# A change to a kernel

A Trainium2 kernel in raw Bass. Each change is traced through the code before it is run; then its result is given, and at the end why.

## The inputs

From the reference program:

~~~python
D_MODEL = 1024
BATCH = 1
SEQ = 512
DEPTH = 1
HEAD_DIM = 64
N_Q_HEADS = D_MODEL // HEAD_DIM
N_KV_HEADS = N_Q_HEADS // 4
D_CONV = D_MODEL
CONV_WIDTH = 3
WINDOW = 128
BLOCK = 128
D_FF = ((8 * D_MODEL // 3 + 127) // 128) * 128
EPS = 1e-6
SPLITS = [D_CONV, D_CONV, D_CONV,
          N_Q_HEADS * HEAD_DIM, N_KV_HEADS * HEAD_DIM, N_KV_HEADS * HEAD_DIM,
          D_MODEL, D_MODEL]
D_IN = sum(SPLITS)
kernel_name = "hybrid_gated_conv_swa_encoder_block"
_drawn_inputs = setup_inputs
def setup_inputs(seed: int = 0) -> dict:
    key = jax.random.key(seed)
    ks = jax.random.split(key, 16)
    nrm = jax.random.normal
    f32 = jnp.float32
    L, D = DEPTH, D_MODEL
    return {
        "x": nrm(ks[0], (BATCH, SEQ, D), f32),
        "c": nrm(ks[1], (BATCH, D), f32),
        "w_ada": nrm(ks[2], (L, D, 6 * D), f32) * (0.5 * D ** -0.5),
        "b_ada": nrm(ks[3], (L, 6 * D), f32) * 0.01,
        "norm1_gain": 1.0 + 0.02 * nrm(ks[4], (L, D), f32),
        "w_in": nrm(ks[5], (L, D, D_IN), f32) * D ** -0.5,
        "conv_w": nrm(ks[6], (L, CONV_WIDTH, D_CONV), f32) * CONV_WIDTH ** -0.5,
        "q_gain": 1.0 + 0.02 * nrm(ks[7], (L, HEAD_DIM), f32),
        "k_gain": 1.0 + 0.02 * nrm(ks[8], (L, HEAD_DIM), f32),
        "sink": 0.5 * nrm(ks[9], (L, N_Q_HEADS), f32),
        "w_o": nrm(ks[10], (L, D, D), f32) * D ** -0.5,
        "norm2_gain": 1.0 + 0.02 * nrm(ks[11], (L, D), f32),
        "w_up": nrm(ks[12], (L, D, 2 * D_FF), f32) * D ** -0.5,
        "ffn_conv_w": nrm(ks[13], (L, CONV_WIDTH, D_FF), f32) * CONV_WIDTH ** -0.5,
        "ffn_conv_b": 0.01 * nrm(ks[14], (L, D_FF), f32),
        "w_down": nrm(ks[15], (L, D_FF, D), f32) * D_FF ** -0.5,
    }
def setup_inputs(seed=0):
    import zlib
    import numpy as np
    out = dict(_drawn_inputs(seed))
    spreads = {}
    factors = {'b_ada': 4.606,
     'norm1_gain': 7.692,
     'q_gain': 200.0,
     'k_gain': 200.0,
     'sink': 8.0,
     'norm2_gain': 64.0,
     'ffn_conv_b': 200.0}
    for name, (base, spread) in spreads.items():
        noise = np.random.default_rng([zlib.crc32(name.encode()), seed]).standard_normal(out[name].shape)
        drawn = base * np.exp(spread * noise) if base else spread * noise
        out[name] = __import__('jax').numpy.asarray(drawn.astype(out[name].dtype))
    for name, factor in factors.items():
        out[name] = (out[name] * factor).astype(out[name].dtype)
    return out
~~~

## The kernel

This version passes the check below. Parts that the changes do not touch are left out, as marked.

~~~python
import concourse.bass as bass
from concourse import mybir
from contextlib import ExitStack
import numpy as np
class Tally:
    def __init__(self, eng, sem):
        self.eng, self.sem, self.n, self.turn = eng, sem, 0, 0
    def enter(self, i, per):
        self.start, self.per, self.turn = self.n, per, i * per
    def leave(self, turns):
        assert self.n - self.start == self.per, (self.n - self.start, self.per)
        self.n, self.turn = self.start + turns * self.per, 0
# ... lines 13 to 18 left out
def encoder_block(nc, x, c, w_ada, b_ada, norm1_gain, w_in, conv_w, q_gain, k_gain, sink, w_o,
# ... lines 20 to 22 left out
    MUL, ADD, SUB, MAX = ALU.mult, ALU.add, ALU.subtract, ALU.max
    P = 128
    S, D = x.shape[1], x.shape[2]
    KT = D // P
    NB = S // P
    HD = q_gain.shape[1]
    H = D // HD
    KV = H // 4
    HG = H // KV
    FF = w_down.shape[1]
    FT = FF // P
    PC = 2 * P
    EPS = 1e-6
    BAND = 3 * P
    MASKED = -1e35
    GELU_C, GELU_S = 0.044715, float(np.sqrt(2 / np.pi))
    RS = 1.0 / np.sqrt(HD)
    COL_B, COL_C, COL_U, COL_Q = 0, D, 2 * D, 3 * D
    COL_K = 4 * D
    COL_V = COL_K + KV * HD
    COL_GA = COL_V + KV * HD
    COL_GB = COL_GA + D
# ... lines 45 to 47 left out
    P_WO = P_MIX + NM * KV
    P_UP = P_WO + D // PC
    P_DOWN = P_UP + 2 * (FF // PC)
    CH = [8, 8, FT - 16]
    P_END = P_DOWN + len(CH) * (D // PC)
# ... lines 53 to 67 left out
    with ctx:
# ... lines 69 to 72 left out
        h_hi = sb("h_hi", [P, KT, S], f32r)
        h_lo = sb("h_lo", [P, KT, S], f32r)
        xT = sb("xT", [P, KT, S])
# ... lines 76 to 80 left out
        amp = sb("amp", [P, 2, KT])
# ... lines 82 to 86 left out
        st = sb("st", [P, 8, 16])
        sm = sb("sm", [P, 7, NB, HG])
        a_buf = sb("a_buf", [P, 2, S])
        b_buf = sb("b_buf", [P, 2, S])
# ... lines 91 to 94 left out
        x_nat = sb("x_nat", [P, NB, D], into=start)
        hT = sb("hT", [P, KT, S], into=start)
        ada0 = sb("ada0", [P, RING, 2, D // 2], into=start)
        acc0 = sb("acc0", [P, 2, 2, D // 2], into=start)
# ... lines 99 to 102 left out
        k_st = sb("k_st", [P, 2, KV, S], f32r, into=mixer)
        v_nat = sb("v_nat", [P, NB, KV * HD], into=mixer)
# ... lines 105 to 110 left out
        ada = sb("ada", [P, 2, D], into=mixer)
        acc = sb("acc", [P, D], into=mixer)
        mixer.close()
        k_nat = prob[:, 0, :, :].rearrange("p h j -> p (h j)")[:, 0:NB * KV * HD]
        k_sq = prob[:, 1, :, :].rearrange("p h j -> p (h j)")[:, 0:NB * KV * HD]
# ... lines 116 to 120 left out
        def hb(k):
            return (a_buf, y_buf)[k % 4 // 2][:, k % 2, :]
        par_rows = w_raw[:, 1, :, :].rearrange("p k n -> p (k n)")
        bank = [ctx.enter_context(nc.psum_tensor(f"bank{i}", [P, S], fp32)) for i in range(8)]
        SC, TB, OB, MB = (2, 3), (4, 5), 6, 7
# ... lines 126 to 128 left out
        ada0_in = [sem(f"ada0_in{k}") for k in range(RING)]
        ada_in = [sem(f"ada_in{k}") for k in range(2)]
        w_in_slot = [sem(f"w_loaded{s}") for s in range(2)]
        out_dma = [sem(f"out_stored{s}") for s in range(2)]
        const_done = sem("const_done")
        dist_done = sem("dist_done")
        bias_done = sem("bias_done")
        hi_ready = sem("hi_ready")
        lo_ready = sem("lo_ready")
        units_done = sem("units_done")
        par_t, par_c = sem("par_transposed"), sem("par_copied")
        c_t, c_th = sem("c_transposed"), sem("c_tanh")
        x_sq = sem("x_squared")
        xd_done, xr_done = sem("x_diag"), sem("x_rstd_spread")
        r_copy, xr_pool = sem("x_rstd_copied"), sem("x_normed_by_pool")
        cb_done, pe_ada, mod_read, amp_done = sem("c_spread"), sem("ada_used_by_pe"), sem("mod_read"), sem("amp_done")
        xt_done, xt_out = sem("x_transposed"), sem("xt_copied")
        gemv_done, mod_done = sem("gemv_done"), sem("mod_summed")
        h_lo_pool = sem("h_low_by_pool")
        h_f, h_h, h_ready = sem("h_float"), sem("h_high"), sem("h_ready")
        var_ready, root_ready = sem("var_ready"), sem("root_ready")
        kn_ready, kt_done, kh_done, kl_done = sem("k_normed"), sem("k_transposed"), sem("k_high"), sem("k_low")
        g_act, g_dve = sem("drained_by_act"), sem("drained_by_dve")
        score_free, t_free, o_free, m_free = sem("score_free"), sem("t_free"), sem("o_free"), sem("m_free")
        mix_free = sem("mix_free")
        q_sq, q_hi, q_lo = sem("q_squared"), sem("q_high"), sem("q_low")
        ssq_done, s_done, t_done, pt_h, pv_done = (sem("q_sums"), sem("scores"), sem("p_transposed"),
                                                   sem("pt_high"), sem("pv"))
        v_staged, shift_ready, exp_done, p_ready = sem("v_staged"), sem("shift_ready"), sem("exp_done"), sem("p_ready")
        ma_done = sem("branch_a_gated")
        out_low = sem("outputs_of_low_values")
        m_hi, m_lo, m_lo_dve = sem("merged_high"), sem("merged_low"), sem("merged_low_last")
        x2_done, x2_sq, sum_done, ss_done, diag_done, r_done = (sem("x2"), sem("x2_squared"), sem("x2_summed"),
                                                                sem("norm2_sums"), sem("diag"), sem("rstd_spread"))
        wo_half, x2_half, sq_half, sum_half = (sem("wo_half"), sem("x2_half"), sem("x2_half_squared"),
                                               sem("x2_half_summed"))
        t2_done, h2_h, h2_ready = sem("h2_scaled"), sem("h2_high"), sem("h2_ready")
        a_free, b_free = sem("act_drained_ffn"), sem("dve_drained_ffn")
        conv_done, f_sq, z_done, f_th = sem("ffn_conv"), sem("ffn_squared"), sem("gelu_arg"), sem("gelu_tanh")
        ffn_tiles = sem("ffn_tiles")
        yt_done = sem("y_transposed")
        act_done, dve_done, pool_done = sem("act_steps"), sem("dve_steps"), sem("pool_steps")
        HS = S // 2
# ... lines 172 to 177 stand in the diff
        NT = 10
        STEPS, STEPS_UP = 36, 8
        block = ctx.enter_context(nc.Block())
        @block.sync
        def _(sp):
            def load(i, per, n, src):
                if n >= 2:
                    sp.wait_ge(lo_ready, at(i, 2 * per, 2 * n - 2))
                sp.dma_start(w_raw[:, n % 2, 0:src.shape[1], :], src).then_inc(w_in_slot[n % 2], 16)
            def parameters():
                rows = KT
                for src, n in ((b_ada, 6 * KT), (norm1_gain, KT), (norm2_gain, KT), (conv_w[0], 3 * KT)):
                    sp.dma_start(par_rows[rows:rows + n, 0:P],
                                 src.rearrange("a (f p) -> (a f) p", p=P)).then_inc(par_in, 16)
                    rows += n
                for r, src in enumerate((q_gain, k_gain)):
                    for a in range(2):
                        sp.dma_start(par_rows[rows + r:rows + r + 1, a * HD:(a + 1) * HD], src).then_inc(par_in, 16)
                sp.dma_start(par_rows[0:3 * FT, P:2 * P],
                             ffn_conv_w[0].rearrange("a (f p) -> (a f) p", p=P)).then_inc(par_in, 16)
                sp.dma_start(par_rows[3 * FT:4 * FT, P:2 * P],
                             ffn_conv_b.rearrange("a (f p) -> (a f) p", p=P)).then_inc(par_in, 16)
                sp.dma_start(sink_b[:, :], sink.to_broadcast([P, H])).then_inc(sink_in, 16)
            sp.dma_start(par_rows[0:KT, 0:P], c.rearrange("a (f p) -> (a f) p", p=P)).then_inc(c_in, 16)
            for b in range(NB):
                sp.dma_start(x_nat[:, b, :], x[0, b * P:(b + 1) * P, :]).then_inc(x_in[b], 16)
            for n in range(2 * KT):
                a, k = n // KT, n % KT
                m = n - RING
                if m in PE_ADA:
                    sp.wait_ge(pe_ada, PE_ADA.index(m) + 1)
                elif m >= 0:
                    sp.wait_ge(gemv_done, DVE_ADA.index(m) + 1)
                sp.dma_start(ada0[:, n % RING],
                             w_ada[0, k * P:(k + 1) * P, 0:2 * D].rearrange("p (s n) -> p s n", s=2)[
                                 :, :, a * (D // 2):(a + 1) * (D // 2)]).then_inc(ada0_in[n % RING], 16)
                if n == 3:
                    parameters()
                if n == 5:
                    load(None, 0, 0, wi[:, :, COL_K:COL_K + PC])
            sp.wait_ge(par_t, 2)
            load(None, 0, 1, wi[:, :, COL_V:COL_V + PC])
            with sp.Fori(1, KV + 1) as g1:
                g = g1 - 1
                for n in range(NM):
                    load(g, NM, P_MIX + n, wi[:, :, bass.ds(g1 * PC + (MIX[n] - PC), PC)])
                    for k in ([], [], [0, 1, 2, 3], [4, 5], [6, 7], [])[n]:
                        sp.wait_ge(gemv_done, g * KT + (G0 + k - 1))
                        sp.dma_start(ada[:, k % 2, :],
                                     w_ada[0, k * P:(k + 1) * P, bass.ds(g1 * D + D, D)]).then_inc(ada_in[k % 2], 16)
            for n in range(D // PC):
# ... lines 229 to 239 left out
        def _(pool):
            steps = Tally(pool, pool_done)
            def low(i, per, n):
                for u in range(2):
                    pool.wait_ge(hi_ready, at(i, 2 * per, 2 * n + u + 1))
# ... lines 245 to 258 left out
            for k in range(HT, KT):
                pool.wait_ge(xt_out, k + 1)
                pool.tensor_tensor(hT[:, k, :], xT[:, k, :], b_buf[:, 0, :], MUL).then_inc(xr_pool, 1)
            low(None, 0, 0)
            for k in range(1, HT):
                pool.wait_ge(h_h, k + 1)
                pool.wait_ge(h_f, k + 1)
                pool.tensor_tensor(h_lo[:, k, :], hb(k), h_hi[:, k, :], SUB).then_inc(h_lo_pool, 1)
# ... lines 267 to 272 left out
            with pool.Fori(0, KV) as g:
# ... lines 274 to 280 left out
            for k in range(KT - 2):
                pool.wait_ge(m_hi, k + 1)
                pool.tensor_tensor(h_lo[:, k, :], merged[:, k, :], h_hi[:, k, :], SUB).then_inc(m_lo, 1)
# ... lines 284 to 291 left out
        def _(act):
            steps = Tally(act, act_done)
            def high(i, per, n, units=(0, 1)):
                act.wait_ge(w_in_slot[n % 2], at(i, 16 * per // 2, 16 * (n // 2) + 16))
                if n >= 2:
                    act.wait_ge(units_done, at(i, 2 * per, 2 * n - 2))
# ... lines 298 to 301 left out
            act.activation(c_act[:, 1, :], bank[5][:, 0:KT], ACT.Tanh, scale=0.5).then_inc(c_th, 1)
            def table_of_roots():
                act.activation(st[:, 7, 0:1], ones[:, 0:1], ACT.Sqrt)
            act.wait_ge(const_done, 2)
            table_of_roots()
            for b in range(NB):
                act.wait_ge(x_in[b], 16)
                act.activation(hT[:, 2 * b:2 * b + 2, :].rearrange("p k n -> p (k n)"), x_nat[:, b, :], ACT.Square,
                               accum_out=st[:, 0, b:b + 1]).then_inc(x_sq, 1)
            roots = 0
            def root(i, per, n, cols, src, dst):
                act.wait_ge(var_ready, at(i, per, n + 1))
                act.activation(st[:, dst, 0:cols], st[:, src, 0:cols], ACT.Sqrt).then_inc(root_ready, 1)
            root(None, 0, 0, NB, 1, 2)
            for m in range(KT):
                act.wait_ge(xt_done, m + 1)
                act.activation(xT[:, m, :], bank[m % 4][:, :], ACT.Copy).then_inc(xt_out, 1)
                if m == 3:
                    act.wait_ge(xr_done, 1)
                    act.activation(b_buf[:, 0, :], bank[4][:, :], ACT.Copy).then_inc(r_copy, 1)
# ... lines 322 to 325 left out
            for k in range(KT):
# ... lines 327 to 329 left out
                act.activation(h_hi[:, k, :], hT[:, k, :], ACT.Identity, bias=mod[:, k:k + 1],
                               scale=amp[:, 0, k:k + 1]).then_inc(h_h, 1)
# ... lines 332 to 337 left out
            root(None, 0, 1, NB * KV, 1, 2)
            act.wait_ge(units_done, 4)
            act.activation(v_nat[:, 2, :], bank[6][:, 0:PC], ACT.Copy).then_inc(o_free, 1)
            for j in range(KV):
# ... lines 342 to 346 left out
            with act.Fori(0, KV) as g:
# ... lines 348 to 358 left out
                def squares(u):
                    act.wait_ge(ssq_done, g * 2 + (u + 1))
                    act.activation(b_buf[:, u, :], bank[TB[u]][:, :], ACT.Square).then_inc(q_sq, 1)
                def conv_c(u):
                    unit(2 + u)
                    act.activation(a_buf[:, u, :], bank[u][:, :], ACT.Copy).then_inc(g_act, 1)
# ... lines 365 to 382 left out
                def gate(n):
# ... lines 384 to 386 left out
                    act.activation(b_buf[:, n % 2, :], bank[n % 2][:, :], ACT.Tanh, scale=0.5).then_inc(g_act, 1)
# ... lines 388 to 397 left out
                exps(0)
                turned_high(TS[0])
                exps(1)
                high(g, NM, P_MIX + 4)
                heads_low(0)
                turned_high(TS[1])
                exps(2)
                high(g, NM, P_MIX + 5)
                heads_low(1)
                gate(8)
                turned_high(TS[2][:2])
                exps(3)
                turned_high(TS[2][2:])
                gate(9)
                high(g, NM, P_MIX + 6)
                heads_low(2)
                turned_high(TS[3])
                gate(10)
                heads_low(3)
                gate(11)
            act.wait_ge(units_done, 2 * P_WO)
            for k in range(KT):
                act.wait_ge(mix_free, k + 3)
                act.activation(h_hi[:, k, :], merged[:, k, :], ACT.Copy).then_inc(m_hi, 1)
            table_of_roots()
            for n in range(D // PC):
                high(None, 0, P_WO + n + 1)
                for f in (2 * n, 2 * n + 1):
                    if f >= KT - 2:
                        continue
                    if f in (4, 5):
                        act.wait_ge(b_free, f - 3)
                    else:
                        act.wait_ge(x2_done, f + 1)
                    if f >= 2:
                        act.wait_ge(sum_done, max(f - 2, 1))
                    act.activation(b_buf[:, f % 2, :], xT[:, f, :],
                                   ACT.Square).then_inc(a_free if f in (2, 3) else x2_sq, 1)
            def square_half(i):
                c, f, _ = WO_HALVES[i]
                act.wait_ge(x2_half, i + 1)
                act.wait_ge(sum_done, f - 2)
                act.activation(b_buf[:, f % 2, half(c)], xT[:, f, half(c)], ACT.Square).then_inc(sq_half, 1)
# ... lines 441 to 447 stand in the diff
            root(None, 0, 2 + KV, 2, 1, 2)
# ... lines 449 to 455 stand in the diff
            with act.Fori(0, FF // PC) as j:
                U = 2 * P_UP
                for u in range(2):
                    act.wait_ge(units_done, j * 4 + (U + u + 1))
                    act.activation(pad[u][:, 1:S + 1], bank[2 + u][:, :], ACT.Copy).then_inc(a_free, 1)
                high(j, 2, P_UP + 2)
                for u in range(2):
                    act.wait_ge(conv_done, j * 2 + (u + 1))
                    act.activation(b_buf[:, u, :], a_buf[:, u, :], ACT.Square).then_inc(f_sq, 1)
                for u in range(2):
                    act.wait_ge(z_done, j * 2 + (u + 1))
                    act.activation(b_buf[:, u, :], b_buf[:, u, :], ACT.Tanh,
                                   scale=GELU_C * GELU_S).then_inc(f_th, 1)
                high(j, 2, P_UP + 3)
            def store(q):
                stage = stages[q % 2]
                if q >= 2:
                    act.wait_ge(out_dma[q % 2], 16)
                for u in range(2):
                    act.wait_ge(yt_done, 2 * q + u + 1)
                    act.activation(stage[:, :, u * P:(u + 1) * P],
                                   bank[4 + 2 * (q % 2) + u][:, :].rearrange("p (b n) -> p b n", b=NB),
                                   ACT.Copy).then_inc(a_free, 1)
                act.wait_ge(a_free, 2 + 2 * FF // PC + 2 * q + 2)
                act.dma_start(out_v[:, :, q * PC:(q + 1) * PC], stage).then_inc(out_dma[q % 2], 16)
            stages = [b_buf[:, :, :].rearrange("p u s -> p (u s)").rearrange("p (b n) -> p b n", b=NB),
                      pad_f[:, 0:2 * S].rearrange("p (b n) -> p b n", b=NB)]
            for n in range(P_DOWN, P_END):
                if n + 2 < P_END:
                    high(None, 0, n + 2)
                if n == P_DOWN + 4:
                    store(0)
                if n == P_DOWN + 6:
                    store(1)
                if n == P_DOWN + 10:
                    store(2)
            store(3)
            for s in range(2):
                act.wait_ge(out_dma[s], 32)
        @block.tensor
        def _(pe):
            def three(dst, w_h, w_l, rhs_hi, rhs_lo, first, last):
                pe.matmul(dst, w_h, rhs_hi, start=first, stop=False)
                pe.matmul(dst, w_h, rhs_lo, start=False, stop=False)
                return pe.matmul(dst, w_l, rhs_hi, start=False, stop=last)
# ... lines 501 to 532 left out
            def token_major(n, ks):
                for k in ks:
# ... lines 535 to 538 left out
                    for b in range(NB):
                        dst = bank[4 * n + b][:, 0:PC].rearrange("p (u n) -> p u n", u=2)
                        t = slice(b * P, (b + 1) * P)
                        mm = three(dst, h_hi[:, k, t], h_lo[:, k, t], w_hi[:, n, :, k, :], w_lo[:, n, :, k, :],
# ... lines 543 to 561 left out
            with pe.Fori(0, KV) as g:
# ... lines 563 to 568 left out
                def unit_half(n, a):
                    s, u = (n // 2) % 2, n % 2
                    for k in range(4 * a, 4 * a + 4):
                        mm = three(bank[u][:, :], w_hi[:, s, u, k, :], w_lo[:, s, u, k, :],
                                   h_hi[:, k, :], h_lo[:, k, :], k == 0, k == KT - 1)
# ... lines 574 to 582 left out
                def scores(b, hs):
                    j0, j1 = max(b - 1, 0) * P, min(b + 2, NB) * P
                    for h in hs:
                        pe.wait_ge(q_lo, g * HG + (h + 1))
                        pe.wait_ge(score_free, g * (NB * HG) + (b * HG + h + 1))
                        dst = bank[SC[h % 2]][:, 0:j1 - j0]
                        for p in range(2):
                            mm = pe.matmul(dst, q_st[:, h, b * P:(b + 1) * P],
# ... lines 591 to 637 left out
                            values(b, 2)
                    for b in range(NB):
                        if slot == SCORE_SLOT[b]:
                            scores(b, (0, 1))
                        if slot == SCORE_SLOT[b] + 1:
                            scores(b, (2, 3))
                    if slot in (13, 17):
                        ada_turn((slot - 13) // 4)
                    if slot % 2 == 0:
                        unit_waits(slot // 2)
                    unit_half(slot // 2, slot % 2)
            def tile_k(n, u, k, dst, rhs, k_off, first, last):
                return three(bank[dst][:, :], w_hi[:, n % 2, u, k, :], w_lo[:, n % 2, u, k, :],
                             rhs[0][:, k_off + k, :], rhs[1][:, k_off + k, :], first, last)
            def arriving(i, per, n, banks, rhs, arrival):
                pe.wait_ge(lo_ready, at(i, 2 * per, 2 * n + 2))
                for k in range(KT):
                    pe.wait_ge(*arrival(k))
                    for u in range(2):
                        mm = tile_k(n, u, k, banks[u], rhs, 0, k == 0, k == KT - 1)
                        if k == KT - 1:
                            mm.then_inc(units_done, 1)
            def pair(i, per, n, banks, rhs, kn=8, k_off=0, first=True, last=True):
                for u in range(2):
                    pe.wait_ge(lo_ready, at(i, 2 * per, 2 * n + u + 1))
                    for k in range(kn):
                        mm = tile_k(n, u, k, banks[u], rhs, k_off, first and k == 0, last and k == kn - 1)
                    mm.then_inc(units_done, 1)
            arriving(None, 0, P_WO, (0, 1), (h_hi, h_lo),
                     lambda k: (m_lo, k + 1) if k < KT - 2 else (m_lo_dve, k + 3 - KT))
            pe.wait_ge(m_free, 2 * KV + 1)
            for n in range(1, D // PC - 1):
                pair(None, 0, P_WO + n, (2 * n, 2 * n + 1), (h_hi, h_lo))
            def tile_half(n, u, k, dst, c, first, last):
                return three(bank[dst][:, half(c)], w_hi[:, n % 2, u, k, :], w_lo[:, n % 2, u, k, :],
                             h_hi[:, k, half(c)], h_lo[:, k, half(c)], first, last)
            def sum_turn(c):
                pe.wait_ge(sum_half, 2 * c + 2)
                for b in range(2):
                    mm = pe.transpose(bank[6 + c][:, b * P:(b + 1) * P],
                                      y_buf[:, 0, c * HS + b * P:c * HS + (b + 1) * P], ident[:, :])
                mm.then_inc(ss_done, 1)
            def spread(c):
# ... lines 681 to 688 stand in the diff
                mm.then_inc(units_done if c else wo_half, 1)
# ... lines 690 to 695 stand in the diff
                for k in range(KT):
                    pe.wait_ge(h2_ready, c * KT + k + 1)
                    for u in range(2):
# ... lines 699 to 707 stand in the diff
                pair(j, 2, P_UP + 1, (4, 5), (h_hi, h_lo))
                pe.wait_ge(a_free, j * 2 + 4)
                pair(j, 2, P_UP + 2, (2, 3), (h_hi, h_lo))
            pe.wait_ge(b_free, 2 * (FF // PC))
            pair(None, 0, P_DOWN - 1, (4, 5), (h_hi, h_lo))
            with pe.Fori(0, 2) as i:
                def turn_out(q):
                    for u in range(2):
                        pe.wait_ge(ffn_tiles, i * 4 + (FT + 2 * q + u + 1))
                        pe.wait_ge(a_free, i * 4 + (2 + FT - 2 + 2 * q))
                        for b in range(NB):
                            mm = pe.transpose(bank[4 + 2 * q + u][:, b * P:(b + 1) * P],
                                              (a_buf, y_buf)[q][:, u, b * P:(b + 1) * P], ident[:, :])
                        mm.then_inc(yt_done, 1)
                for q in range(2):
                    for cc in range(3):
                        if cc == 0:
                            pe.wait_ge(ffn_tiles, i * 4 + (FT - 2 + 2 * q))
                        if cc == 2:
                            pe.wait_ge(ffn_tiles, FT)
                        pair(i, 6, P_DOWN + 3 * q + cc, (2 * q, 2 * q + 1), (g_hi, g_lo), kn=CH[cc], k_off=8 * cc,
                             first=cc == 0, last=cc == 2)
                        if q == 1 and cc == 0:
                            turn_out(0)
                turn_out(1)
        @block.vector
# ... lines 734 to 741 stand in the diff
                steps.link(dve.tensor_tensor(t, t, r, MUL))
                steps.link(dve.scalar_tensor_tensor(dst, t, 1.5 * fold, r, ADD, MUL))
            for u in range(2):
                dve.memset(pad_f[:, u * (S + 2):(u + 1) * (S + 2)], 0.0).then_inc(mix_free, 1)
            dve.wait_ge(const_done, 3)
            steps.link(dve.tensor_scalar(a_buf[:, 0, 0:BAND], ndist[:, :], -1.0, None, MUL))
            dve.tensor_tensor(ndist[:, :], ndist[:, :], a_buf[:, 0, 0:BAND], ALU.min).then_inc(dist_done, 1)
            dve.wait_ge(c_th, 1)
            steps.link(dve.scalar_tensor_tensor(c_act[:, 0, :], c_act[:, 1, :], 1.0, bank[5][:, 0:KT], ADD, MUL))
            steps.link(dve.tensor_scalar(c_act[:, 0, :], c_act[:, 0, :], 0.5, None, MUL))
            dve.tensor_scalar(c_b[:, :], ones[:, :], c_act[:, 0, 0:1], 1.0 / P, MUL, MUL).then_inc(cb_done, 1)
            dve.wait_ge(x_sq, NB)
            rsqrt(None, 0, 0, NB, st[:, 0, 0:NB], 1.0 / D, st[:, 5, 0:NB])
            for b in range(NB):
                dve.tensor_scalar(y_buf[:, 1, b * P:(b + 1) * P], ident[:, :], st[:, 5, b:b + 1], None,
                                  MUL).then_inc(xd_done, 1)
            def gemv0(n):
                a, k = n // KT, n % KT
                i = DVE_ADA.index(n)
                dve.wait_ge(ada0_in[n % RING], 16 * (n // RING) + 16)
                if n == 0:
                    dve.tensor_scalar(acc0[:, a], ada0[:, 0], c_act[:, 0, 0:1], None, MUL).then_inc(gemv_done, 1)
                elif n - 1 in PE_ADA:
                    dve.wait_ge(pe_ada, 1)
                    for s in range(2):
                        dve.scalar_tensor_tensor(acc0[:, a, s], ada0[:, n % RING, s], c_act[:, 0, k:k + 1],
                                                 bank[6 + s][:, :], MUL, ADD).then_inc((mod_read, gemv_done)[s], 1)
                else:
                    if n - 2 in PE_ADA:
                        dve.wait_ge(mod_read, 1)
                    dve.wait_ge(gemv_done, i)
                    dve.scalar_tensor_tensor(acc0[:, a], ada0[:, n % RING], c_act[:, 0, k:k + 1], acc0[:, a],
                                             MUL, ADD).then_inc(gemv_done, 1)
            def normed(k):
                dve.wait_ge(xt_out, k + 1)
                dve.wait_ge(r_copy, 1)
                steps.inc(dve.tensor_tensor(hT[:, k, :], xT[:, k, :], b_buf[:, 0, :], MUL))
            def mods(a):
                for s in range(2):
                    dve.wait_ge(mod_done, 2 * a + s + 1)
                    steps.inc(dve.tensor_reduce(mod[:, s * KT + a * HT:s * KT + (a + 1) * HT],
                                                bank[4 + s][:, :].rearrange("p (f n) -> p f n", n=P), AX.X, ADD))
                dve.wait_ge(dve_done, steps.n)
# ... lines 785 to 787 left out
                steps.link(dve.tensor_tensor(m2, m2, b2, ADD))
                dve.scalar_tensor_tensor(amp[:, 0, a * HT:(a + 1) * HT], mod[:, KT + a * HT:KT + (a + 1) * HT], 1.0,
                                         par[:, PA_G1 + a * HT:PA_G1 + (a + 1) * HT], ADD, MUL).then_inc(amp_done, 1)
                dve.wait_ge(amp_done, a + 1)
            def modulated(k):
# ... lines 793 to 798 left out
                dve.tensor_scalar(hb(k), hT[:, k, :], amp[:, 0, k:k + 1], mod[:, k:k + 1], MUL, ADD).then_inc(h_f, 1)
            def h_low(k):
                dve.wait_ge(h_f, k + 1)
                dve.wait_ge(h_h, k + 1)
                dve.tensor_tensor(h_lo[:, k, :], hb(k), h_hi[:, k, :], SUB).then_inc(h_ready, 1)
# ... lines 804 to 826 left out
            steps.link(dve.tensor_reduce(st[:, 0, :], k_sq.rearrange("p (a d) -> p a d", d=HD), AX.X, ADD))
            rsqrt(None, 0, 1, NB * KV, st[:, 0, 0:NB * KV], 1.0 / HD, st[:, 6, :])
            dve.tensor_tensor(k_nat.rearrange("p (a d) -> p a d", d=HD), k_nat.rearrange("p (a d) -> p a d", d=HD),
                              st[:, 6, :].unsqueeze(2).to_broadcast([P, NB * KV, HD]), MUL).then_inc(kn_ready, 1)
# ... lines 831 to 838 left out
            for j in range(KV):
# ... lines 840 to 847 left out
            dve.wait_ge(kl_done, 2 * KV)
            dve.wait_ge(sink_in, 16)
            with dve.Fori(0, KV) as g:
                steps.enter(g, STEPS)
                def gemv(k):
# ... lines 853 to 855 left out
                    else:
                        dve.wait_ge(gemv_done, g * KT + (G0 + k))
                        ins = dve.scalar_tensor_tensor(acc[:, :], ada[:, k % 2, :], c_act[:, 0, k:k + 1], acc[:, :],
                                                       MUL, ADD)
# ... lines 860 to 870 left out
                def query_sums(u):
                    dve.wait_ge(q_sq, g * 2 + (u + 1))
                    steps.link(dve.tensor_reduce(st[:, 0, :].rearrange("p (b h) -> p b h", b=NB)[:, :, 2 * u:2 * u + 2],
                                                 b_buf[:, u, :].rearrange("p (b h d) -> p b h d", b=NB, h=2),
                                                 AX.X, ADD))
                def query_norm():
                    rsqrt(g, 1, 2, NB * HG, st[:, 0, :], 1.0 / HD, sm[:, 6, :, :].rearrange("p b h -> p (b h)"), RS)
                def ada_sums(a):
                    dve.wait_ge(mod_done, g * 2 + (4 + a + 1))
                    dve.tensor_reduce(st[:, 7, a * HT:(a + 1) * HT],
                                      bank[MB][:, :].rearrange("p (f n) -> p f n", n=P), AX.X, ADD).then_inc(m_free, 1)
                def take(b, hs):
                    w = P * len(TS[b])
                    c0 = P if b == 0 else 0
                    for h in hs:
# ... lines 886 to 888 left out
                        dve.scalar_tensor_tensor(prob[:, b % 2, h, 0:w], bank[SC[h % 2]][:, 0:w], sm[:, 6, b, h:h + 1],
                                                 bias[:, h, c0:c0 + w], MUL, ADD).then_inc(score_free, 1)
                def shift(b):
# ... lines 892 to 896 left out
                    dve.tensor_tensor(sm[:, 2, b, :], sm[:, 1, b, :], sink_b[:, bass.ds(g * HG, HG)],
                                      ADD).then_inc(shift_ready, 1)
                def normalise(b):
                    w = P * len(TS[b])
                    dve.wait_ge(exp_done, g * (NB * (HG + 1)) + (b + 1) * (HG + 1))
                    steps.link(dve.tensor_tensor(sm[:, 5, b, :], sm[:, 3, b, :], sm[:, 4, b, :], ADD))
# ... lines 903 to 911 left out
                def heads_out(b):
                    dve.wait_ge(out_low, g * (2 * NB) + (2 * b + 2))
                    for o in range(2):
                        dst = y_buf[o * HD:(o + 1) * HD, :, b * P:(b + 1) * P]
                        dve.tensor_tensor(dst, bank[OB][0:HD, :].rearrange("p (u o q) -> p u o q", u=2, o=2)[:, :, o, :],
                                          dst, ADD).then_inc(o_free, 1)
                def conv_in(u):
                    dve.wait_ge(units_done, g * (2 * NM) + (2 * P_MIX + 4 + u + 1))
                    dve.wait_ge(g_act, g * 8 + (NB + 3 + u))
                    dve.tensor_tensor(pad[u][:, 1:S + 1], bank[u][:, :], a_buf[:, u, :], MUL).then_inc(g_dve, 1)
                def taps(u):
# ... lines 923 to 925 left out
                    steps.link(dve.tensor_scalar(a_buf[:, u, :], pad[u][:, 0:S], w(0), None, MUL))
                    for tap in (1, 2):
                        steps.link(dve.scalar_tensor_tensor(a_buf[:, u, :], pad[u][:, tap:tap + S], w(tap),
                                                            a_buf[:, u, :], MUL, ADD))
                def conv_out(u):
                    dve.wait_ge(units_done, g * (2 * NM) + (2 * P_MIX + 6 + u + 1))
                    dve.scalar_tensor_tensor(a_buf[:, u, :], bank[u][:, :], 0.5, a_buf[:, u, :],
                                             MUL, MUL).then_inc(g_dve, 1)
                def gate_a(u):
                    dve.wait_ge(g_dve, g * 4 + (u + 3))
                    dve.wait_ge(g_act, g * 8 + (NB + 5 + u))
                    dve.scalar_tensor_tensor(a_buf[:, u, :], b_buf[:, u, :], 1.0, a_buf[:, u, :],
                                             ADD, MUL).then_inc(ma_done, 1)
                def merge(u):
                    dve.wait_ge(g_act, g * 8 + (NB + 7 + u))
                    dve.wait_ge(ma_done, g * 2 + (u + 1))
                    steps.link(dve.scalar_tensor_tensor(b_buf[:, u, :], b_buf[:, u, :], 1.0, y_buf[:, u, :], ADD, MUL))
                    dve.scalar_tensor_tensor(merged[:, bass.ds(g * 2 + u, 1), :].rearrange("p a n -> p (a n)"),
                                             b_buf[:, u, :], 0.5, a_buf[:, u, :], MUL, ADD).then_inc(mix_free, 1)
# ... lines 945 to 992 left out
                turned_low(TS[3])
                heads_out(3)
                dve.wait_ge(m_free, g * 2 + 3)
                steps.link(dve.tensor_tensor(mod[:, bass.ds(g * KT + 2 * KT, KT)], st[:, 7, 0:KT],
                                             par[:, bass.ds(g * KT + (PA_B + 2 * KT), KT)], ADD))
                dve.wait_ge(o_free, g * (2 * NB) + (2 * NB + 1))
                merge(0)
                merge(1)
                steps.leave(KV)
            steps.link(dve.scalar_tensor_tensor(amp[:, 1, :], mod[:, 4 * KT:5 * KT], 1.0, par[:, PA_G2:PA_G2 + KT],
                                                ADD, MUL))
            for k in range(KT - 2, KT):
                dve.wait_ge(m_hi, k + 1)
                dve.tensor_tensor(h_lo[:, k, :], merged[:, k, :], h_hi[:, k, :], SUB).then_inc(m_lo_dve, 1)
            for f in range(KT - 1):
                if f < KT - 2:
                    dve.wait_ge(units_done, 2 * P_WO + f + 1)
                    dve.scalar_tensor_tensor(xT[:, f, :], bank[f][:, :], mod[:, 2 * KT + f:2 * KT + f + 1],
                                             xT[:, f, :], MUL, ADD).then_inc(b_free if f in (4, 5) else x2_done, 1)
                if f >= 1:
                    g_ = f - 1
                    if g_ in (2, 3):
                        dve.wait_ge(a_free, g_ - 1)
                    else:
                        dve.wait_ge(x2_sq, g_ + 1 if g_ < 2 else g_ - 1)
                    square_add(dve, g_, sum_done, y_buf, b_buf, ADD)
            def residual_half(i):
                c, f, src = WO_HALVES[i]
                if c == 0:
                    dve.wait_ge(wo_half, i + 1)
                else:
                    dve.wait_ge(units_done, 2 * P_WO + f + 1)
                dve.scalar_tensor_tensor(xT[:, f, half(c)], bank[src][:, half(c)], mod[:, 2 * KT + f:2 * KT + f + 1],
                                         xT[:, f, half(c)], MUL, ADD).then_inc(x2_half, 1)
            def sum_of(i):
                c, f, _ = WO_HALVES[i]
                dve.wait_ge(sq_half, i + 1)
                if f == KT - 2:
                    dve.wait_ge(sum_done, KT - 3)
                else:
                    dve.wait_ge(sum_half, i)
                dve.tensor_tensor(y_buf[:, 0, half(c)], y_buf[:, 0, half(c)], b_buf[:, f % 2, half(c)],
                                  ADD).then_inc(sum_half, 1)
            def factors(c):
# ... lines 1037 to 1043 stand in the diff
                                      MUL).then_inc(diag_done, 1)
# ... lines 1045 to 1058 stand in the diff
            sum_of(0)
            residual_half(1)
# ... lines 1061 to 1075 stand in the diff
                for u in range(2):
                    def w(row):
                        return par[:, bass.ds(j * 2 + (row + u), 1)]
                    dve.wait_ge(a_free, j * 2 + (2 + u + 1))
                    steps.link(dve.tensor_scalar(a_buf[:, u, :], pad[u][:, 0:S], w(PA_FW), w(PA_FB), MUL, ADD))
                    steps.link(dve.scalar_tensor_tensor(a_buf[:, u, :], pad[u][:, 1:S + 1], w(PA_FW + FT),
                                                        a_buf[:, u, :], MUL, ADD))
                    dve.scalar_tensor_tensor(a_buf[:, u, :], pad[u][:, 2:S + 2], w(PA_FW + 2 * FT), a_buf[:, u, :],
                                             MUL, ADD).then_inc(conv_done, 1)
                for u in range(2):
                    dve.wait_ge(f_sq, j * 2 + (u + 1))
                    dve.scalar_tensor_tensor(b_buf[:, u, :], b_buf[:, u, :], 1.0 / GELU_C, a_buf[:, u, :],
                                             ADD, MUL).then_inc(z_done, 1)
                for u in range(2):
                    dve.wait_ge(f_th, j * 2 + (u + 1))
                    steps.link(dve.scalar_tensor_tensor(y_buf[:, u, :], b_buf[:, u, :], 1.0, a_buf[:, u, :], ADD, MUL))
                for u in range(2):
                    dve.wait_ge(units_done, j * 4 + (2 * P_UP + 2 + u + 1))
                    dve.scalar_tensor_tensor(y_buf[:, u, :], bank[4 + u][:, :], 0.5, y_buf[:, u, :],
                                             MUL, MUL).then_inc(b_free, 1)
                for u in range(2):
                    hi = g_hi[:, bass.ds(j * 2 + u, 1), :].rearrange("p a n -> p (a n)")
                    lo = g_lo[:, bass.ds(j * 2 + u, 1), :].rearrange("p a n -> p (a n)")
                    dve.wait_ge(b_free, j * 2 + (2 + u + 1))
                    steps.link(dve.tensor_scalar(hi, y_buf[:, u, :], 1.0, None, MUL))
                    dve.tensor_tensor(lo, y_buf[:, u, :], hi, SUB).then_inc(ffn_tiles, 1)
                steps.leave(FF // PC)
            with dve.Fori(0, 2) as i:
                for q in range(2):
                    for u in range(2):
                        f = 2 * q + u
                        dve.wait_ge(units_done, i * 12 + (2 * P_DOWN + 6 * q + 4 + u + 1))
                        dve.scalar_tensor_tensor((a_buf, y_buf)[q][:, u, :], bank[2 * q + u][:, :],
                                                 mod[:, bass.ds(i * 4 + (5 * KT + f), 1)],
                                                 xT[:, bass.ds(i * 4 + f, 1), :].rearrange("p a n -> p (a n)"),
                                                 MUL, ADD).then_inc(ffn_tiles, 1)
def square_add(dve, f, sum_done, y_buf, b_buf, ADD):
    if f == 0:
        return
    if f == 1:
        ins = dve.tensor_tensor(y_buf[:, 0, :], b_buf[:, 0, :], b_buf[:, 1, :], ADD)
    else:
        dve.wait_ge(sum_done, f - 1)
        ins = dve.tensor_tensor(y_buf[:, 0, :], y_buf[:, 0, :], b_buf[:, f % 2, :], ADD)
# ... lines 1120 to 1138 left out
~~~

## The check

Each version is built for the chip and then run in the instruction-level simulator with its race detector on. The run must end, and the outputs must be finite and agree with the reference within bounds. A version can fail by a data race, a semaphore race, a deadlock, NaN or inf, wrong values, a read of memory that it has not written, or a refusal by the build. The simulator fills memory that was never written with NaN and refuses most reads of bytes that still belong to an earlier tile.

## Change 1, to the kernel above

~~~diff
--- before.py
+++ after.py
@@ -172,6 +172,8 @@
         WO_HALVES = [(0, 6, 6), (0, 7, 7), (1, 6, 4), (1, 7, 5)]
         def half(c):
             return slice(c * HS, (c + 1) * HS)
+        def tb(f):
+            return (a_buf, b_buf)[f % 4 // 2][:, f % 2, :]
         def at(i, per, n):
             return n if i is None else i * per + n
         TS = [[0, 1], [2, 3, 4], [5, 6, 7], [8, 9]]
@@ -441,7 +443,7 @@
             def h2_high(m):
                 c, f = m // KT, m % KT
                 act.wait_ge(t2_done, m + 1)
-                act.activation(h_hi[:, f, half(c)], a_buf[:, f % 2, half(c)], ACT.Identity,
+                act.activation(h_hi[:, f, half(c)], tb(f)[:, half(c)], ACT.Identity,
                                bias=mod[:, 3 * KT + f:3 * KT + f + 1]).then_inc(h2_h, 1)
             for i in range(3):
                 square_half(i)
@@ -449,7 +451,7 @@
             square_half(3)
             for m in range(2 * KT):
                 h2_high(m)
-                if m == 2:
+                if m == 1:
                     root(None, 0, 3 + KV, 2, 1, 2)
                 if m in (4, 6):
                     high(None, 0, P_UP + 1, (m // 2 - 2,))
@@ -681,8 +683,9 @@
                 pe.wait_ge(diag_done, 2 * c + 2)
                 pe.matmul(bank[1 - c][:, 0:HS], ones[:, :], y_buf[:, 1, half(c)], start=True,
                           stop=True).then_inc(r_done, 1)
-            pe.wait_ge(b_free, 2)
             for i, (c, f, dst) in enumerate(WO_HALVES):
+                if c == 1:
+                    pe.wait_ge(b_free, 2)
                 pe.wait_ge(lo_ready, 2 * P_WO + f + 1)
                 for k in range(KT):
                     mm = tile_half(P_WO + f // 2, f % 2, k, dst, c, k == 0, k == KT - 1)
@@ -690,6 +693,7 @@
                 if i == 2:
                     sum_turn(0)
             spread(0)
+            sum_turn(1)
             pe.wait_ge(a_free, 2)
             pe.wait_ge(lo_ready, 2 * P_UP + 2)
             for c in range(2):
@@ -699,9 +703,7 @@
                         mm = tile_half(P_UP, u, k, 2 + u, c, k == 0, k == KT - 1)
                         if c == 1 and k == KT - 1:
                             mm.then_inc(units_done, 1)
-                    if c == 0 and k == 1:
-                        sum_turn(1)
-                    if c == 0 and k == 5:
+                    if c == 0 and k == 4:
                         spread(1)
             with pe.Fori(0, FF // PC - 1) as j:
                 pe.wait_ge(b_free, j * 2 + 2)
@@ -734,8 +736,12 @@
         def _(dve):
             steps = Tally(dve, dve_done)
             def rsqrt(i, per, n, cols, ss, scale, dst, fold=1.0):
+                variance(cols, ss, scale)
+                from_root(i, per, n, cols, dst, fold)
+            def variance(cols, ss, scale):
+                dve.tensor_scalar(st[:, 1, 0:cols], ss, scale, EPS, MUL, ADD).then_inc(var_ready, 1)
+            def from_root(i, per, n, cols, dst, fold=1.0):
                 v, s, r, t = (st[:, m, 0:cols] for m in (1, 2, 3, 4))
-                dve.tensor_scalar(v, ss, scale, EPS, MUL, ADD).then_inc(var_ready, 1)
                 dve.wait_ge(root_ready, at(i, per, n + 1))
                 steps.link(dve.reciprocal(r, s))
                 steps.link(dve.scalar_tensor_tensor(t, v, -0.5 * fold, r, MUL, MUL))
@@ -1037,7 +1043,9 @@
                 dve.wait_ge(ss_done, c + 1)
                 steps.link(dve.tensor_reduce(st[:, 0, 0:2], bank[6 + c][:, 0:HS].rearrange("p (b n) -> p b n", n=P),
                                              AX.X, ADD))
-                rsqrt(None, 0, 2 + KV + c, 2, st[:, 0, 0:2], 1.0 / D, st[:, 5, 0:2])
+                variance(2, st[:, 0, 0:2], 1.0 / D)
+            def diagonal(c):
+                from_root(None, 0, 2 + KV + c, 2, st[:, 5, 0:2])
                 for b in range(2):
                     t = c * HS + b * P
                     dve.tensor_scalar(y_buf[:, 1, t:t + P], ident[:, :], st[:, 5, b:b + 1], None,
@@ -1045,14 +1053,14 @@
             def h2_scaled(m):
                 c, f = m // KT, m % KT
                 dve.wait_ge(r_done, c + 1)
-                if f >= 2:
-                    dve.wait_ge(h2_ready, m - 1)
-                dve.scalar_tensor_tensor(a_buf[:, f % 2, half(c)], xT[:, f, half(c)], amp[:, 1, f:f + 1],
+                if f >= 4:
+                    dve.wait_ge(h2_ready, m - 3)
+                dve.scalar_tensor_tensor(tb(f)[:, half(c)], xT[:, f, half(c)], amp[:, 1, f:f + 1],
                                          bank[1 - c][:, 0:HS], MUL, MUL).then_inc(t2_done, 1)
             def h2_low(m):
                 c, f = m // KT, m % KT
                 dve.wait_ge(h2_h, m + 1)
-                dve.scalar_tensor_tensor(h_lo[:, f, half(c)], a_buf[:, f % 2, half(c)],
+                dve.scalar_tensor_tensor(h_lo[:, f, half(c)], tb(f)[:, half(c)],
                                          mod[:, 3 * KT + f:3 * KT + f + 1], h_hi[:, f, half(c)],
                                          ADD, SUB).then_inc(h2_ready, 1)
             residual_half(0)
@@ -1061,15 +1069,19 @@
             sum_of(1)
             residual_half(2)
             factors(0)
+            diagonal(0)
             sum_of(2)
             residual_half(3)
             sum_of(3)
             for m in range(2 * KT):
                 h2_scaled(m)
-                if m >= 1:
-                    h2_low(m - 1)
+                if m >= 2:
+                    h2_low(m - 2)
+                if m == 1:
+                    factors(1)
                 if m == 3:
-                    factors(1)
+                    diagonal(1)
+            h2_low(2 * KT - 2)
             h2_low(2 * KT - 1)
             with dve.Fori(0, FF // PC) as j:
                 steps.enter(j, STEPS_UP)
~~~

### Trace

1. The hunks in diff order:
   - `tb(f)` is added: f 0,1 is `a_buf[0]`,`[1]`; 2,3 is `b_buf[0]`,`[1]`; 4,5 is `a_buf`; 6,7 is `b_buf`.
   - ACT `h2_high` reads `tb(f)`.
   - ACT `root(None, 0, 3 + KV, ...)` moves from after m=2 to after m=1.
   - PE's `b_free` 2 wait now guards only the c=1 halves (banks 4, 5).
   - PE `sum_turn(1)` (bank 7, `sum_half`, `ss_done`) moves to just after `spread(0)`.
   - PE `spread(1)` (bank 0, `diag_done`, `r_done`) moves from k=5 to k=4.
   - DVE `rsqrt` splits into `variance` and `from_root` (`st`, `var_ready`, `root_ready`).
   - DVE `factors` ends at the variance; `diagonal` does the rest.
   - `h2_scaled` and `h2_low` use `tb`, with the reuse wait `h2_ready` >= m-3 for f >= 4.
   - The DVE loop lags `h2_low` by two, with `factors(1)` at m=1 and `diagonal(1)` at m=3.

2. PE `b_free` wait. With KT=8, the halves are i=0 (f 6, bank 6), i=1 (f 7, bank 7), i=2 (bank 4), i=3 (bank 5). `b_free` is incremented by the residuals of f=4,5, which read banks 4 and 5. Does anything still read banks 6 or 7 when i=0 starts earlier? Bank 6 is last read by `heads_out(3)`. `merge` waits `o_free, g * (2 * NB) + (2 * NB + 1)`, which is 33 at g=3, before it feeds `mix_free`, then `m_hi`, `m_lo_dve` and PE's `arriving`. Bank 7 is read by `ada_sums`, which increments `m_free`, and PE has passed `m_free, 2*KV+1` = 9. Both are ordered without `b_free`. Banks 4 and 5 still get the wait at i=2. The weights are guarded by `lo_ready, 2 * P_WO + f + 1`, unchanged.

3. Could the new PE start create a cycle? At i=2 PE waits for DVE residuals f=4,5, which need `units_done` from the earlier pairs and no `wo_half`. ACT's squares of f=4,5 need `b_free` 1 and 2, also from DVE. No cycle.

4. PE `sum_turn(1)`. It waits `sum_half` 4. DVE runs `residual_half(2)`, `factors(0)`, `diagonal(0)`, `sum_of(2)`, `residual_half(3)`, `sum_of(3)`. `diagonal(0)` needs the ACT root, which follows `square_half(2)`; that needs `x2_half` 3, already issued. `residual_half(3)` needs `units_done` 2*P_WO+8, from i=3, which PE issues before `spread(0)`. `sum_of(3)` needs `square_half(3)`, after that root. Everything is reachable. Bank 7's former contents were read by `residual_half(1)`; its `x2_half` 2 leads to `sq_half` 2, `sum_of(1)` and `sum_half`. No reader collides in bank 7.

5. `st` rows across the split. `factors(1)` at m=1 writes `st[:, 0]` and `st[:, 1]`. The last readers for c=0 were `variance` and the linked `from_root` chain; `h2_scaled(0)` waited `r_done` 1, which implies `diag_done` 2 and so that all of that finished. `from_root` for c=1 writes row 5, read by the c=0 diagonals, closed by the same wait. Its read of row 1 follows `root_ready`, and ACT waited `var_ready` from the variance. Row 2, rewritten by ACT's second root, was read by the c=0 reciprocal, complete before the second variance. Other callers of `rsqrt` get the same instructions and the same number of links, so `STEPS` 36 still holds.

6. ACT root at m=1. ACT order: `h2_high(0)`, `h2_high(1)`, root, `h2_high(2)`. DVE order: `h2_scaled(0)`, `h2_scaled(1)`, `factors(1)`, `h2_scaled(2)`, `h2_low(0)`, `h2_scaled(3)`, `h2_low(1)`, `diagonal(1)`. The root needs `factors(1)`, which needs only `ss_done` 2 from step 4. `h2_low(0)` and `h2_low(1)` need `h2_h` 1 and 2, both before the root. `diagonal(1)` finds its root. No circular wait.

7. PE `spread(1)` at k=4, c=0. The matmuls up to k=4 need `h2_ready` 5, that is `h2_low(4)`, issued at m=6. `diag_done` 4 comes from m=3. `h2_scaled(8)` needs `r_done` 2 and comes after m=7, so `h2_low(4)` is already issued. No deadlock. Bank 0 was last read by the f=0 residual, and h2's c=0 reads use bank 1.

8. Reuse of `tb`. m=4 writes `a_buf[0]` half 0 and waits `h2_ready` 1, which is `h2_low(0)`, issued at m=2; that in turn waited for `h2_high(0)`. m=7 waits 4, which is `h2_low(3)`, issued at m=5. m=8..11 write half 1, disjoint from half 0. m=12 waits 9, `h2_low(8)`, issued at m=10. m=15 waits 12, `h2_low(11)`, issued at m=13. The last two lows follow the loop, so `h2_ready` reaches 16.

9. Are the new `b_buf` writes clear of the squares?
   - m=2,3 write half 0. Its squares were read by `sum_of(0)` and `sum_of(1)`; `sum_of(3)` waits `sum_half` 3 before the loop, so both reads are complete.
   - The full-width squares of f up to 5 were read under `sum_done`, and `sum_of(0)` waits `sum_done` 5.
   - m=10,11 write half 1, read by `sum_of(2)` and `sum_of(3)`. DVE program order is not completion (the Trainium skill's Vector page says DRAIN does not make a same-engine read-after-write safe), but `factors(1)` waited `ss_done` 2, after PE's `sum_half` 4. Ordered.

10. Same-engine read after write: `h2_low(m)` reads what `h2_scaled(m)` wrote, through `t2_done`, ACT and `h2_h`. Its FFN successors: ACT squares into `b_buf` follow `units_done` 2*P_UP+1, which needs `h2_ready` 16 on PE. DVE's `a_buf` writes follow `a_free` 3, behind the same units. Both are closed.

11. `h_hi` and `h_lo` overwrites by h2 still follow `r_done`, issued on PE after all W_o matmuls; matmuls complete in program order by the Trainium skill's TensorE page. Operands remain SBUF and one PSUM input (`bank[1 - c]`) per DVE instruction, which the PSUM page allows.

12. The riskiest new access is `h2_scaled` writing `b_buf` over the square buffers. It is closed by `sum_half` 3 for half 0 and `ss_done` 2 for half 1. No fault was found in the printed lines; parts such as `link` are left out, and they are unchanged. The forecast is a pass.

Verdict before the run: it passes the check (chance of passing: 94 in 100).

### Result

The version passed the check.

## Why change 1 passed

A near version deadlocked:

~~~text
DeadlockException: Deadlock detected!
simulate(): machine quiescent with 49 timeline(s) still parked — deadlock:
  core 0 I-2278: parked on SemWait { wait: SyncWait { sync_type: semaphore, id: 190, ant_name: Some("h2_ready"), wait_mode: sem_ge_imm, wait_value: Some(2), wait_reg: None }, receive_overhead_ns: 29 }
  core 0 I-2298: parked on DeviceA
~~~

From that version to this one:

~~~diff
--- before.py
+++ after.py
@@ -452,5 +452,5 @@
             for m in range(2 * KT):
                 h2_high(m)
-                if m == 2:
+                if m == 1:
                     root(None, 0, 3 + KV, 2, 1, 2)
                 if m in (4, 6):
@@ -694,4 +694,5 @@
                     sum_turn(0)
             spread(0)
+            sum_turn(1)
             pe.wait_ge(a_free, 2)
             pe.wait_ge(lo_ready, 2 * P_UP + 2)
@@ -703,7 +704,5 @@
                         if c == 1 and k == KT - 1:
                             mm.then_inc(units_done, 1)
-                    if c == 0 and k == 1:
-                        sum_turn(1)
-                    if c == 0 and k == 5:
+                    if c == 0 and k == 4:
                         spread(1)
             with pe.Fori(0, FF // PC - 1) as j:
@@ -1079,7 +1078,7 @@
                 if m >= 2:
                     h2_low(m - 2)
-                if m == 2:
+                if m == 1:
                     factors(1)
-                if m == 4:
+                if m == 3:
                     diagonal(1)
             h2_low(2 * KT - 2)
~~~

The easiest break was the handshake between DVE's `factors(1)` and PE's `sum_turn(1)`. `factors(1)` opens with `dve.wait_ge(ss_done, c + 1)`, and only `sum_turn(1)` supplies the second increment.

Here `sum_turn(1)` stands straight after `spread(0)`. It needs only `sum_half` 4, which `sum_of(3)` supplies before DVE's h2 loop begins. So `factors(1)` at m=1, when no `h2_low` has been issued yet, can still be met.

The near version kept `sum_turn(1)` inside PE's loop, after k=1, behind `pe.wait_ge(h2_ready, c * KT + k + 1)`, which is 2 there. Its DVE ran `h2_low(0)` and then `factors(1)` at m=2; `h2_low(1)` came only at m=3. PE waited for `h2_ready` 2, DVE for `ss_done` 2. The message shows a wait on `h2_ready` with value 2; that I-2278 is this PE wait is likely, since no engine is printed.

In the kernel before the change, `h2_low(m - 1)` had issued lows 0 to 2 before `factors(1)` at m=3, so `h2_ready` could reach 2.

Now `spread(1)` after k=4 needs `h2_ready` 5, from `h2_low(4)` at m=6, before `h2_scaled(8)` needs `r_done` 2. The rule, from the code: no wait may depend on an instruction queued behind it.

On a chip. No chip run of this version is shown, and a pass in the simulator leaves that open.

The trace in hindsight. The forecast was right. Step 4 decided it, by showing that `sum_turn(1)` needs only `sum_half` 4; steps 6 and 7 completed it, with both lows after `factors(1)` and `h2_ready` 5 reached by m=6. Step 5's count for `STEPS` 36 and step 12 lean on left-out code such as `link`; the run's pass settles that the build's count holds. The trace did not name how near the removed placement at k=1 stood to a cycle.

To carry over. When a software-pipelined loop gains lag or a wait moves earlier in it, recount which increments have been issued ahead of that wait and whether the other engine's answer stands behind one that has not.
